# A change to a kernel

A Trainium2 kernel in raw Bass. Each change is traced through the code before it is run; then its result is given, and at the end why.

## The inputs

From the reference program:

~~~python
D_MODEL = 1024
BATCH = 1
SEQ = 512
DEPTH = 2
GRID_W = 64
CTX_LEN = 256
N_MIXERS = 2
N_CONV_LAYERS = (DEPTH + 1) // 2
N_ATTN_LAYERS = DEPTH // 2
CONV_WIDTH = 31
HEAD_DIM = 64
N_HEADS = D_MODEL // HEAD_DIM
N_KV_HEADS = N_HEADS // 4
GQA_GROUP = N_HEADS // N_KV_HEADS
QKV_DIM = (N_HEADS + 2 * N_KV_HEADS) * HEAD_DIM
WINDOW = 128
BLOCK = 128
ROPE_BASE = 10000.0
D_FF = 2816
FFN_CONV_WIDTH = 3
EPS = 1e-6
NEG = -1e30
DEPTH_2 = 1
MEM_LEN = 256
RMS_EPS = 1e-6
F_GROUPS = 8
F_GROUP_DIM = 64
F_WIDTH = F_GROUPS * F_GROUP_DIM
MLA_HEADS = 8
QK_NOPE_DIM = 64
QK_ROPE_DIM = 32
V_HEAD_DIM = 64
Q_LORA_RANK = 384
KV_LORA_RANK = 256
ROPE_THETA = 10000.0
Q_BLOCK = 128
MLA_OUT = MLA_HEADS * V_HEAD_DIM
MIX_WIDTH = F_WIDTH + MLA_OUT
IN_WIDTH = F_WIDTH + Q_LORA_RANK + KV_LORA_RANK + QK_ROPE_DIM
IN_SPLITS = (F_WIDTH, F_WIDTH + Q_LORA_RANK, F_WIDTH + Q_LORA_RANK + KV_LORA_RANK)
MEM_HEADS = 4
MEM_HEAD_DIM = D_MODEL // MEM_HEADS
N_EXPERTS = 16
CAPACITY_FACTOR = 2
def setup_inputs(seed=0):
    out = dict(first_inputs(seed))
    for name, value in second_inputs(seed + 1).items():
        if name != "x":
            out[name + "_2"] = value
    return out
def setup_inputs(seed=0):
    import zlib
    import numpy as np
    out = dict(_drawn_inputs(seed))
    spreads = {}
    factors = {'norm1_g': 3.033,
     'conv_b_pw1': 7.6,
     'conv_b_dw': 4.733,
     'conv_ln_g': 2.764,
     'conv_ln_b': 7.015,
     'conv_b_pw2': 5.133,
     'attn_sink': 64.0,
     'ffn_b_dw': 3.63,
     'g_mix_2': 4.56,
     'g_q_lat_2': 8.0,
     'g_kv_lat_2': 8.0,
     'g_mem_q_2': 8.0,
     'g_mem_kv_2': 8.0,
     'g_ffn_2': 4.058,
     'g_final_2': 8.017}
    for name, (base, spread) in spreads.items():
        noise = np.random.default_rng([zlib.crc32(name.encode()), seed]).standard_normal(out[name].shape)
        drawn = base * np.exp(spread * noise) if base else spread * noise
        out[name] = jnp.asarray(drawn.astype(out[name].dtype))
    for name, factor in factors.items():
        out[name] = (out[name] * factor).astype(out[name].dtype)
    return out
~~~

## The kernel

This version passes the check below. Parts that the changes do not touch are left out, as marked.

~~~python
import collections
import math
from contextlib import contextmanager
import numpy as np
import concourse.bass as bass
from concourse import mybir
F32 = mybir.dt.float32
F32R = mybir.dt.float32r
I32 = mybir.dt.int32
ACT = mybir.ActivationFunctionType
ALU = mybir.AluOpType
AX = mybir.AxisListType
P = 128
# ... lines 14 to 16 left out
LAT, CTX = 512, 256
# ... lines 18 to 21 left out
LAT_AT, CTX_AT = PAD, PAD + LAT + 2 * PAD
# ... lines 23 to 33 left out
RAWS, SPLITS = 4, 2
# ... lines 35 to 42 left out
LATENT, BOTH, CONTEXT = [(0, LAT)], [(0, LAT), (LAT, TOK)], [(LAT, TOK)]
# ... lines 44 to 68 left out
class Program:
    def __init__(self, nc, dram):
# ... lines 71 to 106 left out
        self.IDENT = self.keep("IDENT", [P, P], F32)
# ... lines 108 to 113 left out
        self.PS = nc.alloc_psum_tensor("PS", [P, 4, 1024], F32)
# ... lines 115 to 151 left out
        self.prog, self.at_, self.end = prog, (start + 31) // 32 * 32, end
# ... lines 153 to 176 left out
def load_ahead(prog, sp, g, i, s):
    to, u = ahead(g, i, s, RAWS)
    if to is None:
# ... lines 180 to 182 left out
    sp.dma_start(prog.RAW[:, slot, 0:to.length], to.src[u]).then_inc(prog.raw_landed[slot], 16)
def split_hi_ahead(prog, act, g, i, s):
    to, _ = ahead(g, i, s, SPLITS)
    if to is None:
# ... lines 187 to 190 left out
    act.activation(prog.WHI[:, at % SPLITS, 0:to.length], prog.RAW[:, at % RAWS, 0:to.length],
                   ACT.Copy).then_inc(prog.weights_hi, 1)
def split_lo_ahead(prog, dve, g, i, s):
    to, _ = ahead(g, i, s, SPLITS)
    if to is None:
# ... lines 196 to 199 left out
    dve.tensor_tensor(prog.WLO[:, at % SPLITS, 0:to.length], prog.RAW[:, at % RAWS, 0:to.length],
                      f32(prog.WHI[:, at % SPLITS, 0:to.length]), ALU.subtract).then_inc(prog.weights_lo, 1)
# ... lines 202 to 214 left out
def multiply(prog, pe, g, i, s, xh, xl, segments, psum_free, before=0, ready=None):
# ... lines 216 to 218 left out
    to = (before + s) % 4
    last = None
    for k in range(g.k):
# ... lines 222 to 225 left out
        for n, (w, x) in enumerate(((wh, xh), (wh, xl), (wl, xh))):
            for a, b, at in products(segments):
                last = pe.matmul(prog.PS[:, to, at:at + b - a], w, x[:, k, a:b], start=(k == 0 and n == 0),
                                 stop=(k == g.k - 1 and n == 2))
    last.then_inc(prog.unit_done, 1)
def multiply_all(prog, pe, g, xh, xl, segments, psum_free, ready, wait=lambda i, s: None, before=0):
# ... lines 232 to 253 left out
def multiply_first(prog, pe, g, xh, xl, segments, psum_free, ready, wait=lambda i, s: None, before=0):
# ... lines 255 to 270 left out
    prog.first_ring = prog.at("ADAW_0", [P, ADA_RING, 4 * 512], F32, prog.arena + 45536)
# ... lines 272 to 275 left out
def start(prog):
    loaded, consts, silu = prog.sem("loaded"), prog.sem("consts"), prog.sem("silu")
    with prog.block("start") as block:
        @block.sync
        def _(sp):
            sp.dma_start(prog.PRM[:], prog.dram["params"]).then_inc(loaded, 16)
            sp.dma_start(prog.IDENT[:], prog.dram["ident"]).then_inc(loaded, 16)
# ... lines 283 to 301 left out
class Ada:
    def __init__(self, prog, first, end, ring, rows, products=None, turned_at=None, sem=None, landed=None, begun=0):
        self.prog, self.first, self.rounds, self.begun = prog, first, end - first, begun
# ... lines 305 to 311 left out
        self.used, self.kept, self.turned = sem("ada_used"), sem("ada_kept"), sem("ada_turned")
# ... lines 313 to 323 left out
    def multiply_round(self, pe, i):
        if i >= 1:
            pe.wait_ge(self.kept, i)
        for k in range(KD):
            self.multiply_slice(pe, KD * i + k)
        self.turn_round(pe, i)
    def multiply_slice(self, pe, n):
        k, m = n % KD, n - self.begun
        pe.wait_ge(self.landed[m % self.n_slots], 16 * (m // self.n_slots + 1))
        for j in range(4):
            last = pe.matmul(self.products[n // KD][32 * j:32 * j + 32, :], self.prog.SC[:, k, :],
                             self.slots[m % self.n_slots][:, j * 512:(j + 1) * 512], start=(k == 0), stop=(k == KD - 1))
        last.then_inc(self.used, 1)
    def turn_round(self, pe, i):
        pe.wait_ge(self.kept, i + 1)
# ... lines 339 to 344 left out
    def keep_round(self, act, i):
# ... lines 346 to 348 left out
        act.activation(self.rows[:], self.products[i], ACT.Copy).then_inc(self.kept, 1)
# ... lines 350 to 353 left out
        prog = self.prog
# ... lines 355 to 376 left out
                      prog.gap_slices[gap][n][:, j * 512:(j + 1) * 512], start=(n == 0), stop=False)
def blocks(segments):
    at = 0
    for t, (a, b) in enumerate(segments):
        n = (b - a) // 4
        for j in range(4):
            yield slice(32 * j, 32 * j + 32), slice(at, at + n), slice(512 * t, 512 * t + n), a + j * n, a + (j + 1) * n
        at += n
def narrow_parts(segments):
    at = 0
    for t, (a, b) in enumerate(segments):
        n = (b - a) // 4
        yield slice(at, at + n), slice(512 * t, 512 * t + n)
        at += n
def sum_blocks(prog, pe, sums, x, segments, start, stop):
    for rows, _, cols, a, b in blocks(segments):
        last = pe.matmul(sums[rows, cols], prog.ONES[:, 0:32], x(a, b), start=start, stop=stop)
    return last
def spread_blocks(prog, pe, wide, narrow, segments):
    for rows, cols, _, a, b in blocks(segments):
# ... lines 397 to 402 stand in the diff
    def __init__(self, prog, gain, shift, segments, reg=None):
        self.prog, self.gain, self.shift, self.segments = prog, gain, shift, segments
        self.tok = tok = segments[-1][1]
        self.out_hi, self.out_lo = prog.XNH, prog.XNL
        reg = reg or prog.region(prog.tmp, prog.top)
        self.sq = reg.take("SQ", [P, 2, tok])
        self.scaled = reg.take("SCALED", [P, 2, tok])
        self.rstd = prog.PS[:, 3, 0:tok]
        width = tok // 4
        self.root_of = reg.take("ROOT", [P, width])
        self.mean = prog.PS[:, 2, :]
        self.squared, self.summed, self.root = prog.sem("squared"), prog.sem("summed"), prog.sem("root")
        self.inverted, self.rstd_done = prog.sem("inverted"), prog.sem("rstd")
        self.normed, self.full = prog.sem("normed"), prog.sem("full")
        self.hi, self.lo = prog.sem("hi"), prog.sem("lo")
    def on_scalar(self, act):
        self.statistics_on_scalar(act)
        self.chunks_on_scalar(act)
    def statistics_on_scalar(self, act, landed=lambda k: None):
        for k in range(KD):
# ... lines 423 to 427 left out
        for to, of in narrow_parts(self.segments):
            ins = act.activation(self.root_of[:, to], self.mean[:, of], ACT.Sqrt, bias=self.prog.EPSC[:, 0:1])
# ... lines 430 to 469 left out
class Squares:
    def __init__(self, prog, squares, total):
        self.prog, self.sq, self.total = prog, squares, total
        prog.squares = total
        self.tok = total.shape[-1]
        self.squared, self.added = prog.sem("x_squared"), prog.sem("x_added")
    def on_scalar(self, act, k, kept, value):
        act.wait_ge(kept, value)
# ... lines 478 to 492 left out
class PreparedNorm(Norm):
# ... lines 494 to 512 left out
    def factor_on_vector(self, dve):
# ... lines 514 to 517 left out
        dve.scalar_tensor_tensor(self.diag.rearrange("p (j t) -> p j t", t=P), self.prog.IDENT[:].unsqueeze(1).to_broadcast(wide), float(D),
                                 self.root_of.unsqueeze(2).to_broadcast(wide), ALU.mult, ALU.mult).then_inc(self.diagonal, 1)
def conv_tap(prog, dve, steps, chunk, tap, others=0):
# ... lines 521 to 528 left out
def gated_convolution(prog, g, before):
    with prog.block("pw1") as block:
        before = before(prog.region(prog.arena, prog.arena + 26624))
# ... lines 532 to 534 left out
        prog.convolved = lambda k: C[:, k, :] if k < DVE_CHUNKS else V[:, k, 0:CLEN]
# ... lines 536 to 543 left out
        psum_free, sigmoid, gated, padded = prog.sem("psum_free"), prog.sem("sigmoid"), prog.sem("gated"), prog.sem("pad")
# ... lines 545 to 549 left out
        ada = prog.conv_ada = Ada(prog, 1, 3, [ring[:, n, :] for n in range(LATER_RING)], rows, turned_at=prog.PS[:, 0, 768:960])
        late_ring = prog.late_ring = [prog.at(f"ADAL{n}", [P, 4 * 512], F32, prog.arena + at)[:]
                                      for n, at in enumerate((71392, 39392, 47584))]
        PS = prog.PS
# ... lines 554 to 629 left out
        def _(dve):
# ... lines 631 to 641 left out
            def step(i, s):
# ... lines 643 to 646 left out
                for t, a, b, at in pieces(BOTH):
                    to = (LAT_AT, CTX_AT)[t] + a - BOTH[t][0]
                    ins = dve.scalar_tensor_tensor(V[:, 2 * i + s // 2, to:to + b - a], prog.PS[:, s - 1, at:at + b - a],
# ... lines 650 to 663 left out
            for u in range(g.n):
                step(u // 4, u % 4)
                if u == FIRST_TAPS:
                    for c in range(2):
                        tap_matrix(c)
                if u == g.n - 1:
                    for c in range(2, PE_CHUNKS):
                        tap_matrix(c)
                if u >= FIRST_TAPS:
                    n = u - FIRST_TAPS
                    work(EARLY_TAPS[n * len(EARLY_TAPS) // steps:(n + 1) * len(EARLY_TAPS) // steps])
            work(LATE_TAPS)
        @block.tensor
        def _(pe):
            def wait(i, s):
                if s % 2 == 0:
                    pe.wait_ge(gated, 2 * i + s // 2 + 1)
            before.sums_on_tensor(pe)
            for n in range(ADA_RING):
                first.multiply_slice(pe, n)
# ... lines 684 to 690 stand in the diff
                pe.wait_ge(diag, c + 1)
                if c == 1:
                    pe.wait_ge(gated, 2 + g.n // 2)
                if c < 2:
                    pe.wait_ge(shifted[c], 16 * 4 * SHIFTS)
                else:
                    pe.wait_ge(conv_kept, c - 1)
                    pe.wait_ge(moved, 4 * SHIFTS * (c - 1))
                for t in range(SHIFT):
                    for (a, b, at), ps in zip(SPANS, PE_PSUM[c % 2]):
                        for j in range(4):
                            last = pe.matmul(ps[32 * j:32 * j + 32, :], DIAG[c][:, t, j, :],
                                             V4[c][:, j, at + t:at + t + b - a], start=(t == 0), stop=(t == SHIFT - 1))
                    if t == SHIFT - 1:
                        last.then_inc(convolved, 1)
                    between(c, t)
            def between(c, t):
                if (c, t) == (2, 5):
                    ada.turn_round(pe, 0)
                for n in [n for n, at in slice_at.items() if at == (c, t)]:
                    if n == KD:
                        pe.wait_ge(ada.kept, 1)
                    ada.multiply_slice(pe, n)
# ... lines 714 to 733 left out
class LayerNormSilu:
    def __init__(self, prog):
        self.prog = prog
# ... lines 737 to 742 left out
        self.ada = Ada(prog, 3, 4, prog.late_ring, rows, [prog.PS[:, 2, 0:512]], prog.PS[:, 0, 0:192], landed=prog.ada_landed)
# ... lines 744 to 752 left out
    def on_scalar(self, act):
        for to, of in narrow_parts(BOTH):
            ins = act.activation(self.narrow[:, 0, to], self.mean_sum[:, of], ACT.Copy)
        ins.then_inc(self.mean_kept, 1)
        for k in range(KD):
            act.wait_ge(self.centred, k + 1)
            if k >= 2:
                act.wait_ge(self.sq_summed, k - 1)
            for a, b, at in self.spans:
                ins = act.activation(self.tmp[:, k % 2, a:b], self.prog.convolved(k)[:, at:at + b - a], ACT.Square)
            ins.then_inc(self.squared, 1)
        act.wait_ge(self.sq_summed, KD)
        for to, of in narrow_parts(BOTH):
            ins = act.activation(self.narrow[:, 1, to], self.var[:, of], ACT.Sqrt, bias=self.prog.EPSC[:, 0:1])
        ins.then_inc(self.root, 1)
        for k in range(KD):
            act.wait_ge(self.normed, k + 1)
            if k >= 2:
                act.wait_ge(self.lo, k - 1)
            act.activation(self.full[:, k % 2, :], self.tmp[:, k % 2, :], ACT.Silu, bias=self.prog.prm("ln_b", k),
                           scale=self.prog.prm("ln_g", k)).then_inc(self.act_full, 1)
# ... lines 774 to 791 stand in the diff
            for a, b, at in self.spans:
                ins = dve.tensor_tensor(self.prog.convolved(k)[:, at:at + b - a], self.prog.convolved(k)[:, at:at + b - a], self.mean[:, a:b], ALU.subtract)
            ins.then_inc(self.centred, 1)
        conditions = self.prog.conv_ada.conditions(dve, self.conditioned, [(0, 2, 6)], [(0, 1)])
        dve.wait_ge(self.root, 1)
        dve.reciprocal(self.narrow[:, 1, :], self.narrow[:, 1, :]).then_inc(self.inverted, 1)
        dve.wait_ge(self.rstd_done, 1)
        for k in range(KD + 1):
            if k < KD:
                if k >= 2:
                    dve.wait_ge(self.act_full, k - 1)
                for a, b, at in self.spans:
                    ins = dve.tensor_tensor(self.tmp[:, k % 2, a:b], self.prog.convolved(k)[:, at:at + b - a], self.rstd[:, a:b], ALU.mult)
                ins.then_inc(self.normed, 1)
            if k >= 1:
                dve.wait_ge(self.hi, k)
                dve.tensor_tensor(self.prog.XNL[:, k - 1, :], self.full[:, (k - 1) % 2, :], f32(self.prog.XNH[:, k - 1, :]),
                                  ALU.subtract).then_inc(self.lo, 1)
        conditions.wait()
def convolution_output(prog, g, gate, bias):
    with prog.block(g.name) as block:
        norm = LayerNormSilu(prog)
        ada = norm.ada
        psum_free, scaled = prog.sem("psum_free"), prog.sem("scaled")
# ... lines 816 to 850 left out
                if u < g.n - 1:
                    split_lo_ahead(prog, dve, g, u // 4, u % 4)
                else:
                    squares.on_vector(dve, u - 1)
                    step = ada.finish(dve, [(1, 0, 2)], [(1, 0)])
                dve.wait_ge(scaled, u + 1)
                dve.tensor_tensor(prog.X[:, u, :], tmp[:, u % 2, :], prog.X[:, u, :], ALU.add).then_inc(psum_free, 1)
                if u < g.n - 1:
                    squares.on_vector(dve, u - 1)
                else:
                    split_lo_ahead(prog, dve, g, u // 4, u % 4)
            squares.on_vector(dve, g.n - 1)
            step.wait()
        @block.tensor
        def _(pe):
            norm.on_tensor(pe)
            pe.nop().then_inc(psum_free, 4)
            def ready(k):
                pe.wait_ge(norm.lo, k + 1)
                if k in (3, 6):
                    ada.multiply_slice(pe, 3 + k // 3)
# ... lines 872 to 877 stand in the diff
                if u == 6:
                    pe.wait_ge(psum_free, 4 + 5)
# ... lines 880 to 885 stand in the diff
        squares = squares_in_arena(prog, segments[-1][1])
        @block.sync
        def _(sp):
            for u in range(g.n):
                load_ahead(prog, sp, g, u // 4, u % 4)
        @block.scalar
        def _(act):
            for u in range(g.n):
                split_hi_ahead(prog, act, g, u // 4, u % 4)
                squares.on_scalar(act, u, psum_free, 4 + u + 1)
        @block.vector
        def _(dve):
            for u in range(g.n):
                if u < g.n - 1:
                    split_lo_ahead(prog, dve, g, u // 4, u % 4)
                else:
                    squares.on_vector(dve, u - 1)
                dve.wait_ge(prog.unit_done, g.base + u + 1)
                for t, (a, b) in enumerate(segments):
                    ins = dve.scalar_tensor_tensor(prog.X[:, u, a:b], prog.PS[:, u % 4, a:b], gate(u, t),
                                                   prog.X[:, u, a:b], ALU.mult, ALU.add)
                ins.then_inc(psum_free, 1)
                if u < g.n - 1:
                    squares.on_vector(dve, u - 1)
                else:
                    split_lo_ahead(prog, dve, g, u // 4, u % 4)
            squares.on_vector(dve, g.n - 1)
        @block.tensor
# ... lines 914 to 919 stand in the diff
        norm = before()
        reg = prog.region(prog.arena, prog.tmp)
        HH, HL = reg.take("HH", [P, HID, tok], F32R), reg.take("HL", [P, HID, tok], F32R)
        Y = prog.region(prog.tmp, prog.top).take("Y", [P, 4, tok])
        psum_free = prog.sem("psum_free")
        centre, silu, tap = ([prog.sem(f"{n}{grp}") for grp in range(2)] for n in ("centre", "silu", "tap"))
        hidden, hid_hi, hid_lo = ([prog.sem(f"{n}{grp}") for grp in range(2)] for n in ("hidden", "hid_hi", "hid_lo"))
        per = ups[0].n + downs[0].n
        def first(grp, down):
            return per * grp + (ups[0].n if down else 0)
        after = follow and follow(psum_free, 2 * per)
        squares = totals and totals(prog, tok)
        if squares is not None:
            ada = Ada(prog, GAP_ROUNDS[0], GAP_ROUNDS[0] + 1, prog.gap_slices[0][:2], prog.at("ADAR_5", [P, 512], F32, prog.tmp + 13056),
                      [prog.gap_products], prog.PS[:, 2, 0:192], begun=GAP_SLICES)
        def coef(grp, i, s, n):
            return prog.prm(f"ffn{layer}", (2 * HID * grp + 4 * i + s) * 4 + n)
        @block.sync
        def _(sp):
            if after is not None:
# ... lines 940 to 1031 left out
            for grp in range(2):
                dve.nop().then_inc(hid_lo[grp], 2)
            norm.on_vector(dve)
            if squares is not None:
                ada.finish(dve, [(1, 4, 6)], [(1, 1)])
            for grp in range(2):
                run_units(dve, ups[grp].n, lambda i, s: up(grp, i, s))
                run_units(dve, downs[grp].n, lambda i, s: down(grp, i, s))
            if after is not None:
                after.on_vector(dve)
            if squares is not None:
                squares.on_vector(dve, KD - 1)
        @block.tensor
        def _(pe):
            def chunk_ready(k):
                pe.wait_ge(norm.lo, k + 1)
                if squares is not None and k == KD - 1:
                    ada.turn_round(pe, 0)
            def third_slot(i, s):
                if squares is not None and isinstance(i, int) and (i, s) == (0, 2):
                    pe.wait_ge(ada.step, 1)
# ... lines 1053 to 1062 stand in the diff
                             before=first(grp, False))
                multiply_behind(prog, pe, downs[grp], HH, HL, segments, psum_free,
                                lambda k: pe.wait_ge(hid_lo[grp], 2 + k + 1), first(grp, True))
            if squares is not None:
                pe.wait_ge(psum_free, 4 + first(1, True) + KD - 1)
                multiply_gap_slices(prog, pe, 1, range(GAP_FIRST))
            if after is not None:
                after.on_tensor(pe)
def window_qkv(prog, g, before):
    with prog.block("qkv") as block:
        reg = prog.region(prog.arena, prog.top)
        QT = prog.QT = reg.take("QT", [P, KD, LAT])
        KT = prog.KT = reg.take("KT", [P, 2, TOK])
        VT = prog.VT = reg.take("VT", [P, TOK // P, KV_HEADS * HEAD_DIM])
        late = prog.region(reg.at_, prog.top)
        V = late.take("VF", [P, 2, TOK])
        prog.MASKS = reg.take("MASKS", [P, 2, 5 * BLOCK])
        AXIAL = late.take("AXIAL", [P, 2, LAT])
        ROT = late.take("ROT", [P, P])
        norm = before(late)
        behind = prog.region(late.at_, late.end)
# ... lines 1084 to 1086 left out
        PS = prog.PS
        upper = lambda slot: PS[:, slot, 512:1024]
        ada = Ada(prog, GAP_ROUNDS[1], GAP_ROUNDS[1] + 1, [ring[:, n, :] for n in range(KD - GAP_SLICES)], rows,
                  [prog.gap_products], PS[:, 2, 512:704], begun=GAP_SLICES)
        psum_free, loaded = prog.sem("psum_free"), prog.sem("loaded")
        v_turned, v_kept = prog.sem("v_turned"), prog.sem("v_kept")
        rotated, cosined, sined, roped = prog.sem("rotated"), prog.sem("cosined"), prog.sem("sined"), prog.sem("roped")
        attention = window_attention(prog, behind, psum_free, lambda u: 4 + u + 1, loaded, roped, sined, ada)
# ... lines 1095 to 1116 left out
            sp.wait_ge(loaded, 48)
        @block.tensor
        def _(pe):
            def turn_values(h):
                pe.wait_ge(psum_free, 4 + h + 1)
                for c in range(TOK // P):
                    last = pe.transpose(PS[:, h, c * P:(c + 1) * P], V[:, h, c * P:(c + 1) * P], prog.IDENT[:])
                last.then_inc(v_turned, 1)
            def rotate(r):
                if r < 2:
                    pe.wait_ge(v_kept, r + 1)
                    pe.wait_ge(loaded, 32)
                else:
                    pe.wait_ge(sined, r - 1)
                pe.wait_ge(psum_free, 4 + first_turned + r + 1)
                if r == ahead_of_end:
                    pe.wait_ge(ada.step, 1)
                    pe.wait_ge(ada.kept, ada.rounds)
                pe.matmul(rotation(r), ROT[:], tiles[r], start=True, stop=True).then_inc(rotated, 1)
            norm.sums_on_tensor(pe)
# ... lines 1137 to 1142 stand in the diff
            pe.wait_ge(ada.kept, 1)
            for u in range(2, g.n):
                if u in (4, 5):
                    pe.wait_ge(v_kept, u - 3)
                multiply(prog, pe, g, u // 4, u % 4, prog.XNH, prog.XNL, segments(u), psum_free)
                if u == 2:
                    turn_values(0)
                    turn_values(1)
                if u >= 3:
                    rotate(u - 3)
                if u == 4:
                    ada.turn_round(pe, 0)
            attention.scores(pe, 0)
            rotate(g.n - 3)
            attention.rest_on_tensor(pe)
        @block.scalar
        def _(act):
            norm.on_scalar(act)
            ada.keep_round(act, 0)
            for u in range(g.n):
# ... lines 1163 to 1187 left out
        def _(dve):
            def rope(r):
# ... lines 1190 to 1192 left out
                dve.tensor_tensor(turned[:, r % 2, :], rotation(r), AXIAL[:, 1, :], ALU.mult).then_inc(sined, 1)
                dve.wait_ge(cosined, r + 1)
                dve.wait_ge(sined, r + 1)
# ... lines 1196 to 1213 left out
def window_attention(prog, reg, psum_free, kept, loaded, roped, sined, ada):
# ... lines 1215 to 1221 left out
    PS = prog.PS
# ... lines 1223 to 1254 left out
    def scores(pe, n):
# ... lines 1256 to 1259 left out
        if n == 0:
            pe.wait_ge(psum_free, kept(9))
            pe.wait_ge(sined, 8)
# ... lines 1263 to 1272 left out
    def transposes(pe, n, some, first=0):
        if first == 0:
            pe.wait_ge(normed, 2 * n + 2)
            if n == 0:
                pe.wait_ge(psum_free, kept(10))
                pe.wait_ge(sined, 9)
        for g, group in enumerate(some, first):
# ... lines 1280 to 1282 left out
            for c in group:
                for h in range(2):
                    to = at % 2 * 512 + (2 * (c - group[0]) + h) * P
                    last = pe.transpose(PS[:, 2, to:to + P], T[:, n % BUFS, h, AT + c * P:AT + (c + 1) * P],
                                        prog.IDENT[:])
            last.then_inc(turned, 1)
    def values(pe, n):
        t, b = n // NB, n % NB
        if n == 0:
            pe.wait_ge(psum_free, kept(11))
        if n == NB:
            pe.wait_ge(sined, 10)
        if b == 0 and t >= 2:
            pe.wait_ge(out_free, t - 1)
        for g, group in enumerate(groups(n)):
            pe.wait_ge(copied, first_group[n] + g + 1)
            for c in group:
                for h, rows in enumerate(halves):
                    head = (2 * (t // 4) + h) * HEAD_DIM
                    last = pe.matmul(out(n)[rows, b * BLOCK:(b + 1) * BLOCK],
                                     prog.VT[:, chunks(n)[c], head:head + HEAD_DIM], PT[:, n % 2, c, h, :],
                                     start=(c == 0), stop=(c == len(chunks(n)) - 1))
        if b == NB - 1:
            last.then_inc(attended, 1)
# ... lines 1307 to 1312 stand in the diff
                values(pe, n - 1)
            transposes(pe, n, groups(n)[2:], 2)
# ... lines 1315 to 1320 stand in the diff
        dve.wait_ge(loaded, 48)
    def maxima(dve, n):
        dve.wait_ge(scored, n + 1)
        mask = prog.MASKS[:, 0 if n % NB == 0 else 1, 0:width(n)]
        for h in range(2):
            head = 2 * (n // NB) + h
            dve.tensor_tensor_reduce(T[:, n % BUFS, h, AT:AT + width(n)], PS[:, h, CTX:CTX + width(n)], mask,
                                     1.0, nsink[:, head:head + 1], ALU.add, ALU.min,
                                     stats[:, n % BUFS, h, 0:1]).then_inc(maxed, 1)
    def rest_on_vector(dve, behind_second):
        def normalise(n):
            for h in range(2):
                dve.wait_ge(exped, 2 * n + h + 1)
                dve.reciprocal(stats[:, n % BUFS, h, 2:3], stats[:, n % BUFS, h, 1:2]).then_inc(inverted, 1)
            for h in range(2):
                p = T[:, n % BUFS, h, AT:AT + width(n)]
                dve.wait_ge(inverted, 2 * n + h + 1)
                dve.tensor_scalar(p, p, stats[:, n % BUFS, h, 2:3], None, ALU.mult).then_inc(normed, 1)
        def keep_lo(t):
            dve.wait_ge(out_hi, t + 1)
            dve.tensor_tensor(prog.XNL[:, t, 0:LAT], out(NB * t), f32(prog.XNH[:, t, 0:LAT]),
# ... lines 1342 to 1385 left out
MEM_HEADS, MEM_DIM = 4, 256
# ... lines 1387 to 1390 left out
def mixing_input(prog, w_in, q_up, kv_up, psum_free, base):
# ... lines 1392 to 1398 left out
    prog.mix_end = reg.at_
# ... lines 1400 to 1423 left out
    PS = prog.PS
# ... lines 1425 to 1442 left out
    rotated, cosined, sined, rope_done = prog.sem("rotated"), prog.sem("cosined"), prog.sem("sined"), prog.sem("roped")
    v_turned, v_kept, butterfly = prog.sem("v_turned"), prog.sem("v_kept"), prog.sem("butterfly")
    def kept(v):
        return 4 + base + v + 1
# ... lines 1447 to 1466 left out
    def chunk_on_scalar(act, k):
        if k == 0:
            act.wait_ge(gains, 1)
        act.wait_ge(psum_free, kept(k - KD))
# ... lines 1471 to 1500 left out
    def on_tensor(pe):
# ... lines 1502 to 1522 left out
        def rotate(r):
            raw, _, v, bank = roped[r]
            pe.wait_ge(psum_free, kept(v))
            if r >= 1:
                pe.wait_ge(f_kept, 4 + r)
            pe.matmul(upper(bank), ROT[:], raw, start=True, stop=True).then_inc(rotated, 1)
# ... lines 1529 to 1537 left out
        def turn_values(p):
            pe.wait_ge(psum_free, kept(first_kv + 4 + p))
# ... lines 1540 to 1543 left out
            for t in range(LAT // P):
                last = pe.transpose(upper(2 + p % 2)[:, t * P:(t + 1) * P], V[:, p % 2, t * P:(t + 1) * P], prog.IDENT[:])
# ... lines 1546 to 1574 left out
        pe.wait_ge(psum_free, kept(first_q - 1))
        pe.wait_ge(scaled, 5)
        pe.wait_ge(sined, 1)
# ... lines 1578 to 1591 left out
    def on_scalar(act):
# ... lines 1593 to 1607 left out
        for v, (g, u) in enumerate(units_of):
# ... lines 1609 to 1619 left out
            if v in (3, 4, 5):
                for k in range(2 * v - 6, min(2 * v - 4, 5)):
                    act.wait_ge(psum_free, kept(k))
                    act.activation(SQ[:, k, :], U[:, k, :], ACT.Square).then_inc(squared, 1)
            if v >= first_q:
                act.wait_ge(prog.unit_done, g.base + u + 1)
                act.wait_ge(psum_free, kept(v - 1))
                to, by = dest(v)
                if v == first_q + 2:
                    act.wait_ge(tables_done, 2)
                act.activation(to, PS[:, v % 4, 0:LAT], ACT.Copy, scale=by).then_inc(psum_free, 1)
# ... lines 1631 to 1651 left out
    def on_gpsimd(pool):
        pool.wait_ge(tables_done, 2)
        for r, (raw, _, v, _) in enumerate(roped):
            pool.wait_ge(psum_free, kept(v))
# ... lines 1656 to 1658 left out
    def on_vector(dve):
# ... lines 1660 to 1687 left out
        def rope(r):
            _, to, _, bank = roped[r]
# ... lines 1690 to 1692 left out
            dve.tensor_tensor(turned[:, r % 2, :], upper(bank), SIN[:], ALU.mult).then_inc(sined, 1)
            dve.wait_ge(cosined, r + 1)
            dve.wait_ge(sined, r + 1)
            dve.tensor_tensor(to, part[:, r % 2, :], turned[:, r % 2, :], ALU.add).then_inc(rope_done, 1)
# ... lines 1697 to 1722 left out
        def keep_input(v):
            to, by = dest(v)
            dve.wait_ge(prog.unit_done, w_in.base + v + 1)
            dve.scalar_tensor_tensor(to, PS[:, v % 4, 0:LAT], by, RSTD[:], ALU.mult, ALU.mult).then_inc(psum_free, 1)
# ... lines 1727 to 1765 left out
def latent_attention(prog):
    with prog.block("mla") as block:
# ... lines 1768 to 1778 left out
        PS, Y = prog.PS, prog.Y
# ... lines 1780 to 1793 left out
        def _(pe):
# ... lines 1795 to 1810 left out
            def fourier(c):
                to = (banks + outs)[c]
                for r in range(4):
                    for im in range(2):
                        last = pe.matmul(to[:, r * P:(r + 1) * P], Y[:, r, im, c, :], prog.DFT[:, r, im, :],
# ... lines 1816 to 1824 left out
            def transpose(n, i):
                pe.wait_ge(exped, 4 * n + i + 1)
                bank_free(i, n)
                for c in range(LAT // P):
                    last = pe.transpose(banks[i % 2][:, c * P:(c + 1) * P], T[n % 2][:, i, c * P:(c + 1) * P], prog.IDENT[:])
                last.then_inc(turned, 1)
            def spread_factors(g, pair):
# ... lines 1832 to 1834 left out
                for b in range(NB):
                    for h in range(2):
                        i = 2 * pair + h
                        last = pe.matmul(banks[pair][64 * h:64 * h + 64, b * BLOCK:(b + 1) * BLOCK],
                                         factor[:, NB * g + b, i:i + 1].to_broadcast([P, 64]), prog.IDENT[:], start=True, stop=True)
# ... lines 1840 to 1851 left out
                            last = pe.matmul(outs[pair][64 * h:64 * h + 64, b * BLOCK:(b + 1) * BLOCK],
                                             prog.VT[:, c, head:head + V_DIM], PT[n % 2][:, 2 * pair + h, c * P:(c + 1) * P],
                                             start=(c == 0), stop=(c == LAT // P - 1))
                    if b == NB - 1:
                        last.then_inc(attended, 1)
            scores(0)
            for c in range(4):
                fourier(c)
            scores(1)
            for n in range(STEPS):
                transpose(n, 0)
                transpose(n, 1)
                if n + 2 < STEPS:
                    nope_scores(n + 2, 0)
                transpose(n, 2)
                if n + 2 < STEPS:
                    nope_scores(n + 2, 1)
                transpose(n, 3)
                if n + 2 < STEPS:
                    rope_scores(n + 2)
                if n % NB == NB - 1:
# ... lines 1873 to 1878 stand in the diff
            dve.wait_ge(zeroed, 1)
            def minima(n):
                if n >= 2:
                    dve.wait_ge(turned, 4 * (n - 2) + 4)
                for i in range(4):
                    dve.wait_ge(scored, 4 * n + i + 1)
                    dve.tensor_tensor_reduce(T[n % 2][:, i, :], strip(i), zeros[:], 1.0, 3e38, ALU.add, ALU.min,
                                             least_of[:, n % 2, i:i + 1]).then_inc(least, 1)
            def invert(n):
                dve.wait_ge(exped, 4 * n + 4)
                dve.reciprocal(factor[:, n, :], total[:, n % 2, :]).then_inc(inverted, 1)
            def scale_outs(g):
                for pair in range(2):
                    p = 2 * g + pair
                    dve.wait_ge(attended, p + 1)
                    dve.wait_ge(wide_kept, p + 1)
                    if g >= 1:
                        dve.wait_ge(out_lo, p - 1)
                    dve.tensor_tensor(SCALED[:, pair, :], outs[pair], WIDE[:, pair, :], ALU.mult).then_inc(out_scaled, 1)
            def keep_lo(g):
                for pair in range(2):
# ... lines 1900 to 1961 left out
def memory_inputs(prog, gemms):
    with prog.block("mem_in") as block:
        reg = prog.region(prog.arena, prog.top)
        QM, KM = reg.take("QM", [P, KD, LAT]), reg.take("KM", [P, KD, CTX])
        VF, VT = reg.take("VF", [P, 2, CTX]), reg.take("VT", [P, KD, CTX // P, P])
# ... lines 1967 to 1972 left out
        PS, XNH, XNL = prog.PS, prog.XNH, prog.XNL
# ... lines 1974 to 1981 left out
        psum_free = prog.sem("psum_free")
# ... lines 1983 to 1995 left out
        def kept(v):
            return 4 + v + 1
# ... lines 1998 to 2002 left out
        def _(pe):
            def turn_values(u):
                pe.wait_ge(psum_free, kept(first[2] + u))
                if u >= 1:
                    pe.wait_ge(v_kept, u)
                for c in range(CTX // P):
                    last = pe.transpose(upper(3)[:, c * P:(c + 1) * P], VF[:, u % 2, c * P:(c + 1) * P], prog.IDENT[:])
                last.then_inc(v_turned, 1)
            def scores(n):
                h, b = n // NB, n % NB
                if b == 0:
                    pe.wait_ge(psum_free, kept(first[3] + DIMS * h + 1))
# ... lines 2015 to 2020 left out
            def transposes(n):
# ... lines 2022 to 2026 left out
                for c in range(CTX // P):
                    last = pe.transpose(upper(2 + n % 2)[:, c * P:(c + 1) * P], T[:, n % RING, c * P:(c + 1) * P], prog.IDENT[:])
                last.then_inc(turned, 1)
            def values(n):
                h, b = n // NB, n % NB
                if b == 0:
                    if h < 2:
                        pe.wait_ge(psum_free, kept(first[3] + KD - 3 + 2 * h))
# ... lines 2035 to 2074 left out
        def _(act):
# ... lines 2076 to 2082 left out
            for v, (n, g, u) in enumerate(units_of):
# ... lines 2084 to 2096 left out
                if n == 0:
                    act.wait_ge(psum_free, kept(v))
# ... lines 2099 to 2101 left out
                act.wait_ge(psum_free, kept(v - 1))
                to, width, by = ((KM[:, u, :], CTX, -MEM_DIM ** -0.5), (VF[:, u % 2, :], CTX, 1.0), (QM[:, u, :], LAT, 1.0))[n - 1]
                act.activation(to, PS[:, v % 4, 0:width], ACT.Copy, scale=by).then_inc(psum_free, 1)
# ... lines 2105 to 2212 left out
    slots, before, use = [], [], []
# ... lines 2214 to 2225 left out
class Moe:
    def __init__(self, prog):
# ... lines 2228 to 2235 left out
        self.S = prog.at("SLOTS", [P, LAT // P, KEPT_ROWS * CAPACITY], F32R, ring + 32768)
        self.slots_at = ring + 32768
        kept = prog.region(self.slots_at + 16384, prog.top)
        self.RANKS = kept.take("RANKS", [P, LAT], F32R)
        self.PICK = kept.take("PICKR", [P, EXPERTS], F32R)
        self.GATE_HI = kept.take("GATEHI", [P, LAT], F32R)
        self.GATE_LO = kept.take("GATELO", [P, LAT], F32R)
        self.SLOT_T = kept.take("SLOTT", [P, LAT // P, EXPERTS])
        self.IOTA = kept.take("IOTA", [P, CAPACITY])
        self.scratch = kept.at_
        self.scratch_end = (prog.top - (EARLY - 1) * UNIT * 4) // 64 * 64
        self.R = kept.take("R", [P, KD, P])
        self.unsplit = kept.at_
# ... lines 2249 to 2255 left out
        self.slots, self.before, self.use = ring_slots(UNITS)
def memory_output(prog, g):
    moe = prog.moe
    with prog.block("router") as block:
# ... lines 2260 to 2267 left out
        psum_free, landed, gained = prog.sem("psum_free"), prog.sem("landed"), prog.sem("gained")
# ... lines 2269 to 2274 left out
        PS, E = prog.PS, slice(0, EXPERTS)
# ... lines 2276 to 2297 left out
        def _(pe):
# ... lines 2299 to 2305 left out
            def turn(n):
# ... lines 2307 to 2309 left out
                for k in range(4):
                    last = pe.transpose(spot(n)[:, k * P:(k + 1) * P], X[:, 4 * h + k, t * P:(t + 1) * P], prog.IDENT[:])
                last.then_inc(turned, 1)
            pe.nop().then_inc(psum_free, 4)
            for u in range(g.n):
                multiply(prog, pe, g, u // 4, u % 4, prog.XNH, prog.XNL, LATENT, psum_free)
                if u >= 1:
                    score(u - 1)
            score(KD - 1)
            pe.wait_ge(summed, KD - 1)
            for t in range(NT):
                last = pe.matmul(upper(1)[:, t:t + 1], SUMX[:, t * P:(t + 1) * P], prog.ONES[:, 0:1], start=True, stop=True)
            last.then_inc(meant, 1)
            pe.wait_ge(logits_kept, 1)
            for t in range(NT):
                last = pe.transpose(PS[:, 0, t * EXPERTS:(t + 1) * EXPERTS], LT[E, t * P:(t + 1) * P], prog.IDENT[E, E])
            last.then_inc(logits, 1)
            turn(0)
            turn(1)
            pe.wait_ge(probs, 1)
            for t in range(NT):
                last = pe.transpose(PS[E, 1, t * P:(t + 1) * P], L[:, t, :], prog.IDENT[:])
# ... lines 2332 to 2341 stand in the diff
                act.wait_ge(turned, n + 1)
                if n >= 2:
                    act.wait_ge(hT_lo, n - 1)
                t, h = blocks_of[n]
                act.activation(T[:, n % 2, :], spot(n), ACT.Copy, scale=RSTD[:, t:t + 1]).then_inc(scaled, 1)
                act.wait_ge(scaled, n + 1)
                act.activation(HTH[:, t, h * 512:(h + 1) * 512], T[:, n % 2, :], ACT.Copy).then_inc(hT_hi, 1)
            prog.use_table_of(act, ACT.Sqrt)
            for u in range(g.n):
                split_hi_ahead(prog, act, g, u // 4, u % 4)
                act.wait_ge(psum_free, 4 + u + 1)
                if u >= 2:
                    act.wait_ge(summed, max(u - 2, 1))
                act.activation(SQX[:, u % 2, :], X[:, u, 0:LAT], ACT.Square).then_inc(squared, 1)
            act.wait_ge(logitsT, 1)
            act.activation(LT[E, :], PS[E, 0, 512:1024], ACT.Copy).then_inc(logits_kept, 1)
            act.wait_ge(meant, 1)
            act.activation(RSTD[:], upper(1)[:, 0:NT], ACT.Sqrt, bias=prog.EPSC[:, 0:1]).then_inc(root, 1)
            prog.use_table_of(act, ACT.Exp)
            act.wait_ge(step, 3)
# ... lines 2362 to 2368 left out
            act.activation(moe.PICK[E, :], prog.IDENT[E, E], ACT.Copy)
# ... lines 2370 to 2373 left out
        def _(pool):
            for n, (t, h) in enumerate(blocks_of):
                pool.wait_ge(hT_hi, n + 1)
                to = slice(h * 512, (h + 1) * 512)
                pool.tensor_tensor(HTL[:, t, to], T[:, n % 2, :], f32(HTH[:, t, to]), ALU.subtract).then_inc(hT_lo, 1)
# ... lines 2379 to 2437 left out
def experts(prog, last_gain, out):
    moe = prog.moe
    with prog.block("moe") as block:
# ... lines 2441 to 2452 left out
        bank = lambda n: prog.PS[:, n // 2, n % 2 * 512:n % 2 * 512 + 512]
        banks = lambda n: prog.PS[:, :, :].rearrange("p s (h t) -> p (s h) t", h=2)[:, n:n + 2, :]
        A_PS, B_PS, AT_PS, BT_PS, Y_PS = (bank(n) for n in (0, 7, 1, 2, 3))
        PAIRS_PS = (banks(4), banks(6), banks(4), banks(6))
        spots = gather_spots()
        G_PS = [bank(4)[:, 0:GROUP * CAPACITY], bank(5)[:, 0:GROUP * CAPACITY]]
# ... lines 2459 to 2479 left out
        def _(pe):
# ... lines 2481 to 2500 left out
            def turn(x, ps, ready):
                for c in range(HALF_K):
                    last = pe.transpose(ps[:, c * P:(c + 1) * P], x[:, c * P:(c + 1) * P], prog.IDENT[:])
# ... lines 2504 to 2506 left out
                    pe.wait_ge(hot, e + 1)
                    pe.wait_ge(y_lo, e + 1)
                if pair >= 2:
                    pe.wait_ge(added, 4 * e + pair - 1)
                for n, y in enumerate((YH, YL)):
                    for half in range(2):
                        rows = slice(64 * half, 64 * half + 64)
                        last = pe.matmul(PAIRS_PS[pair][:, half, :], y[rows, pair * P:(pair + 1) * P], ST[rows, e % 2, :],
                                         start=(n == 0), stop=(n == 1))
                last.then_inc(scattered, 1)
            def sum_pair(pair):
                pe.wait_ge(squared, pair + 1)
                for c in range(2):
                    last = sum_blocks(prog, pe, mean, lambda a, b: SQ[:, pair, c, a:b], LATENT, pair == 0 and c == 0, pair == 3 and c == 1)
                last.then_inc(summed, 1)
            gathers = [(0, k) for k in range(KD)]
            def gather_here(e, j):
                if (e, j) in spots:
                    gathers.append(spots[e, j])
                    gather(*gathers[-1])
# ... lines 2527 to 2532 stand in the diff
            for j in range(PART):
                unit(first_gate(0) + j, j, lambda k: XS[:, 0, k, :], A_PS)
            for e in range(EXPERTS):
                if e >= 2:
                    pe.wait_ge(added, 4 * (e - 1))
                for j in range(PART):
                    unit(first_up(e) + j, j, lambda k: XS[:, e % KEPT_ROWS, k, :], B_PS)
                    if j == 1:
                        pe.wait_ge(a_kept, e + 1)
                        if e >= 1:
                            pe.wait_ge(gated, e)
                        turn(A, AT_PS, a_turned)
                    gather_here(e, j)
                if e < LAST_E:
                    for j in range(PART):
                        unit(first_gate(e + 1) + j, j, lambda k: XS[:, (e + 1) % KEPT_ROWS, k, :], A_PS)
                        if j == 1:
                            pe.wait_ge(b_kept, e + 1)
                            turn(B, BT_PS, b_turned)
                        gather_here(e, PART + j)
# ... lines 2553 to 2579 left out
        def _(act):
            def keep_rows(grp, k):
                if k % 2 == 0:
                    act.wait_ge(gathered, KD * grp + k + 1)
                    to, ps = rows_of(grp, k)
                    act.activation(to, ps, ACT.Copy, scale=gain[:, k, 0:1]).then_inc(rows_kept[0], 1)
# ... lines 2586 to 2617 left out
        def _(dve):
# ... lines 2619 to 2629 left out
            def keep_rows(grp, k):
                if k % 2 == 1:
                    dve.wait_ge(gathered, KD * grp + k + 1)
                    to, ps = rows_of(grp, k)
                    dve.tensor_scalar(to, ps, gain[:, k, 0:1], None, ALU.mult).then_inc(rows_kept[1], 1)
# ... lines 2635 to 2673 left out
    prog = Program(nc, dram)
# ... lines 2675 to 2683 left out
    prog.moe = Moe(prog)
    stages = []
    add = lambda name, f: stages.append((name, f))
# ... lines 2687 to 2702 left out
    for _, stage in stages:
# ... lines 2704 to 2836 left out
~~~

## The check

Each version is built for the chip and then run in the instruction-level simulator with its race detector on. The run must end, and the outputs must be finite and agree with the reference within bounds. A version can fail by a data race, a semaphore race, a deadlock, NaN or inf, wrong values, a read of memory that it has not written, or a refusal by the build. The simulator fills memory that was never written with NaN and refuses most reads of bytes that still belong to an earlier tile.

## Change 1, to the kernel above

~~~diff
--- before.py
+++ after.py
@@ -397,6 +397,10 @@
         pick = prog.IDENT[:, rows.start:rows.start + 1].to_broadcast([P, P])
         last = pe.matmul(wide[:, a:b], pick, narrow[:, cols], start=True, stop=True)
     return last
+def idle_products(prog, pe, bank, n):
+    to = prog.PS[:, bank // 2, bank % 2 * 512:bank % 2 * 512 + P]
+    for _ in range(n):
+        pe.matmul(to, prog.IDENT[:], prog.IDENT[:], start=True, stop=True)
 def chunks_of(pe, norm):
     return norm and (lambda k: pe.wait_ge(norm.lo, k + 1))
 class Norm:
@@ -684,7 +688,9 @@
             before.spread_on_tensor(pe)
             for n in range(ADA_RING, KD):
                 first.multiply_slice(pe, n)
+            idle_products(prog, pe, 3, 5)
             first.turn_round(pe, 0)
+            idle_products(prog, pe, 3, 9)
             pe.nop().then_inc(psum_free, g.n)
             multiply_all(prog, pe, g, prog.XNH, prog.XNL, lambda u: BOTH, psum_free, chunks_of(pe, before), wait)
             def convolve(c):
@@ -774,18 +780,25 @@
             act.wait_ge(self.act_full, k + 1)
             act.activation(self.prog.XNH[:, k, :], self.full[:, k % 2, :], ACT.Copy).then_inc(self.hi, 1)
     def on_tensor(self, pe):
+        idle_products(self.prog, pe, 6, 3)
         pe.wait_ge(self.mean_kept, 1)
         spread_blocks(self.prog, pe, self.mean, self.narrow[:, 0, :], BOTH).then_inc(self.mean_done, 1)
+        idle_products(self.prog, pe, 6, 8)
         for k in range(KD):
+            if k >= 1:
+                idle_products(self.prog, pe, 6, 1)
             pe.wait_ge(self.squared, k + 1)
             sum_blocks(self.prog, pe, self.var, lambda a, b: self.tmp[:, k % 2, a:b], BOTH,
                        k == 0, k == KD - 1).then_inc(self.sq_summed, 1)
         for n in range(2):
             self.ada.multiply_slice(pe, n)
+        idle_products(self.prog, pe, 6, 5)
         pe.wait_ge(self.inverted, 1)
         spread_blocks(self.prog, pe, self.rstd, self.narrow[:, 1, :], BOTH).then_inc(self.rstd_done, 1)
-        for n in range(2, 4):
-            self.ada.multiply_slice(pe, n)
+        self.ada.multiply_slice(pe, 2)
+        idle_products(self.prog, pe, 0, 6)
+        self.ada.multiply_slice(pe, 3)
+        idle_products(self.prog, pe, 0, 5)
     def on_vector(self, dve):
         dve.wait_ge(self.mean_done, 1)
         for k in range(KD):
@@ -872,6 +885,7 @@
             multiply_first(prog, pe, g, prog.XNH, prog.XNL, lambda u: BOTH, psum_free, ready)
             for n in range(6, KD):
                 ada.multiply_slice(pe, n)
+            idle_products(prog, pe, 6, 4)
             pe.wait_ge(ada.kept, 1)
             for u in range(2, g.n):
                 multiply(prog, pe, g, u // 4, u % 4, prog.XNH, prog.XNL, BOTH, psum_free)
@@ -880,6 +894,7 @@
                     ada.turn_round(pe, 0)
             pe.wait_ge(psum_free, 4 + g.n - 1)
             multiply_gap_slices(prog, pe, 0, range(GAP_FIRST))
+            idle_products(prog, pe, 2, 4)
 def project(prog, g, xh, xl, segments, gate):
     with prog.block(g.name) as block:
         psum_free = prog.sem("psum_free")
@@ -914,6 +929,8 @@
         def _(pe):
             pe.nop().then_inc(psum_free, 4)
             multiply_all(prog, pe, g, xh, xl, lambda u: segments, psum_free, None)
+            pe.wait_ge(psum_free, 4 + g.n - 3)
+            idle_products(prog, pe, 0, 5)
 def conv_ffn(prog, ups, downs, layer, segments, gate, before, follow=None, totals=None):
     tok = segments[-1][1]
     with prog.block("ffn") as block:
@@ -1053,10 +1070,16 @@
             norm.sums_on_tensor(pe)
             if squares is not None:
                 multiply_gap_slices(prog, pe, 0, range(GAP_FIRST, GAP_SLICES))
+            else:
+                idle_products(prog, pe, 3, 6)
             norm.spread_on_tensor(pe)
             if squares is not None:
                 for n in range(GAP_SLICES, KD):
+                    idle_products(prog, pe, 3, 4)
                     ada.multiply_slice(pe, n)
+                idle_products(prog, pe, 3, 6)
+            else:
+                idle_products(prog, pe, 3, 14)
             for grp in range(2):
                 multiply_all(prog, pe, ups[grp], prog.XNH, prog.XNL, lambda u: segments, psum_free,
                              None if grp else chunk_ready, third_slot if grp == 0 else lambda i, s: None,
@@ -1137,6 +1160,7 @@
             multiply_gap_slices(prog, pe, 1, range(GAP_FIRST, GAP_SLICES))
             norm.spread_on_tensor(pe)
             for n in range(GAP_SLICES, KD):
+                idle_products(prog, pe, 3, 6)
                 ada.multiply_slice(pe, n)
             pe.nop().then_inc(psum_free, 4)
             multiply_first(prog, pe, g, prog.XNH, prog.XNL, segments, psum_free, chunks_of(pe, norm))
@@ -1307,6 +1331,9 @@
     def rest_on_tensor(pe):
         for n in range(1, BUFS):
             scores(pe, n)
+        pe.wait_ge(psum_free, kept(10))
+        pe.wait_ge(sined, 9)
+        idle_products(prog, pe, 5, 8)
         for n in range(STEPS):
             transposes(pe, n, groups(n)[:2])
             if n >= 1:
@@ -1315,6 +1342,7 @@
             if n + BUFS < STEPS:
                 scores(pe, n + BUFS)
         values(pe, STEPS - 1)
+        idle_products(prog, pe, 4, 5)
     def prepare(dve):
         dve.tensor_scalar(nsink[:], prog.prm("sink", 0, HEADS), -1.0, None, ALU.mult).then_inc(negated, 1)
         dve.wait_ge(negated, 1)
@@ -1873,6 +1901,7 @@
                     for pair in range(2):
                         spread_factors(n // NB, pair)
                 values(n)
+            idle_products(prog, pe, 0, 7)
         @block.vector
         def _(dve):
             dve.memset(zeros[:], 0.0).then_inc(zeroed, 1)
@@ -2332,10 +2361,12 @@
             last.then_inc(rows, 1)
             for n in range(2, len(blocks_of)):
                 turn(n)
+            idle_products(prog, pe, 1, 45)
             pe.wait_ge(slots, 1)
             for t in range(NT):
                 last = pe.transpose(PS[:, 0, t * EXPERTS:(t + 1) * EXPERTS], WORK[E, t * P:(t + 1) * P], prog.IDENT[E, E])
             last.then_inc(slot_turned, 1)
+            idle_products(prog, pe, 1, 4)
         @block.scalar
         def _(act):
             def keep_turned(n):
@@ -2527,6 +2558,7 @@
             def rows_ready():
                 for by in range(2):
                     pe.wait_ge(rows_kept[by], sum(k % 2 == by for _, k in gathers))
+            idle_products(prog, pe, 1, 4)
             for k in range(KD):
                 gather(0, k)
             rows_ready()
~~~

### Trace

1. The hunks, in order.
- New `idle_products(prog, pe, bank, n)`: `n` matmuls of `IDENT` by `IDENT` into 128 columns of bank `bank` (slot `bank // 2`, half `bank % 2`). It has no increment and no wait.
- `pw1`: 5 and 9 products in bank 3, around `first.turn_round`.
- `LayerNormSilu.on_tensor`: bank 6 (3, 8, 7 times 1, then 5) and bank 0 (6 and 5). The slices 2 and 3 are unrolled.
- `convolution_output`: 4 in bank 6, then 4 in bank 2 at the end.
- `project`: a wait on `psum_free` for `4 + g.n - 3`, then 5 in bank 0.
- `conv_ffn`: bank 3 around `spread_on_tensor` in the `else` branch, and after it in the squares branch.
- `window_qkv`: 6 in bank 3 before each late slice.
- `window_attention`: waits `kept(10)` and `sined` 9, then 8 in bank 5; 5 in bank 4 at the end.
- `latent_attention`: 7 in bank 0 at the end.
- Router: 45 and 4 in bank 1.
- `experts`: 4 in bank 1 at the start.

2. Is the instruction legal? `IDENT` is `[P, P]` F32 and both operands are in SBUF. `to` is 128 fp32 columns at offset 0 or 512 of a 1024-column slot, so 512 bytes inside one 2 KiB bank. `start=True` clears bits over that whole bank, by the Trainium skill's PSUM page. The test everywhere is twofold: no other engine reading that bank, and no open accumulation group in it or live result in the 128 columns written. `IDENT` is loaded in the `start` block. The operand question closes.

3. Can the products upset a semaphore? They increment nothing. The TensorE page says matmuls complete in program order, so a following `then_inc` still means its own producer. The `for n in range(2, 4)` loop becomes slice 2, slice 3: same order, same `used` counts. Closed.

4. `pw1`, bank 3 = slot 1, columns 512:640. The printed `Norm` uses `PS[:, 2, :]` for the mean and `PS[:, 3, 0:tok]` for rstd, which are banks 4 to 7. Unit 1 writes slot 1 afterwards on the same engine. Is bank 3 the product bank of `first`? If it were, the scalar copy `keep_round` would race with the first 5. The constructor of `first` and the default `products` are left out, so this remains open. Nothing printed puts it there.

5. `LayerNormSilu`. The addresses of `mean_sum`, `mean`, `var` and `rstd` are left out. What the waits imply: slices 0 and 1 go to `PS[:, 2, 0:512]` (bank 4) right after the `var` sums, before scalar's Sqrt is awaited, so `var` cannot occupy bank 4. `mean` and `rstd` need 768 columns each, a whole slot pair. Bank 6 is idle-written until `inverted`, then rstd is spread; afterwards only bank 0 is used. That fits rstd in slot 3 and mean in slot 0.
With that layout, is bank 0 still read by vector? Vector subtracts `self.mean` for all `k`, then waits for `root`, then increments `inverted`; the PE passes `inverted` before bank 0. Root itself needs every `squared`, each after `centred`. So the mean is dead. Under this layout the bank 6 products precede the rstd spread on the same queue. The layout itself is not printed.

6. `convolution_output`, 4 in bank 6 after `multiply_first`. Who last reads slot 3? Vector's multiply by `self.rstd`. `ready(k)` waits `norm.lo` for `k + 1`; at `k = 7` that is `lo >= 8`, after vector's `normed` for chunk 7 on its FIFO. `multiply_first` takes units 0 and 1, since the loop resumes at `range(2, g.n)`; unit 3 overwrites slot 3 later. Closed.
At the end, bank 2 is slot 1 lower. The wait `psum_free >= 4 + 8 - 1 = 11` covers units 0 to 6, so unit 5 (slot 1) is drained: vector's add waits `scaled` before it increments. Unit 7 is in slot 3. `gap_products` must not be bank 2, because four products would erase partial sums.

7. Where can `gap_products` be? In `window_qkv` units 0 and 1 run before `pe.wait_ge(ada.kept, 1)` and units from 2 on run after it. The same pattern surrounds the `PS[:, 2, 0:512]` products in `convolution_output`. The wait for unit 6, a slot 2 unit, before the first gap slices points to slot 2 as well. That keeps the partial sums out of banks 2 and 3. The definition is left out, so this is an inference, but it agrees with every printed wait.

8. `project`. With `g.n = 8` the wait is for 9 = 4 + 4 + 1, so unit 4 has been drained. Units 0 and 4 are the only slot 0 units. Units 5, 6 and 7 live in slots 1, 2 and 3. Vector reads `PS[:, u % 4, a:b]` and increments on its last segment. Can the wait hang? All units are already issued, so vector reaches it. Closed.

9. `conv_ffn`. Second-layer branch: 6 in bank 3 between the sums and the spread. The base `Norm` has its sums in slot 2 and rstd in slot 3, so slot 1 is untouched; the first unit to use it comes later on the PE. In the squares branch the 4 products alternate with slices of the open gap group; a different bank leaves its bits alone. `PreparedNorm`'s own sums bank is left out, but in the squares branch the products follow the spread, by which time the PE has consumed a diagonal derived from those sums. `window_qkv` is the same case.

10. `window_attention`, bank 5. Prior users include the rotations and the Ada turned strip `PS[:, 2, 512:704]`. The strip is released by `pe.wait_ge(ada.step, 1)` inside `rotate(ahead_of_end)`. The added waits are two of those that `transposes(pe, 0, ...)` makes before writing both halves of slot 2, `kept(10) = 15` and `sined` 9. Do they deadlock? The PE has already issued every unit and `rotate(g.n - 3)`, and neither wait depends on `transposes`. Scores use slots 0 and 1. Closed.

11. Bank 4 at the end. `values(15)` waits `copied` for every group of the last block, so no copy still reads slot 2. Output lies elsewhere: values at `n == 0` waits `kept(11)`, the slot 3 unit. Closed.

12. `latent_attention`, bank 0. The last WIDE copies and output scalings may be running. Is bank 0 one of `banks` or `outs`? If so, a race with scalar's `wide_kept` copy or vector's `scale_outs` follows. If it is a score strip, `minima` copied it to `T` before `exped`, which the PE awaited in `transpose(7, 3)`. The map is left out; four strips, two banks and two outs fill eight banks.

13. Router, bank 1: `PS[E, 0, 512:1024]` is read by scalar, then `logits_kept` is awaited by the PE before the turns. The slot transposes use bank 0 and `rows` bank 2. `spot(n)` is left out. The final 4 fall in bank 1, with scalar or vector reading bank 0. `experts`: bank 1 is `AT_PS`, first written later by `turn(A, AT_PS, a_turned)` on the same queue; gathers use banks 4 and 5. Closed.

14. Weighing. Every place with a printed bank map closes. The open ones include bank 3 against `first`, the `LayerNormSilu` layout, bank 0 in `latent_attention` and `spot(n)`; the printed waits speak for free banks or are silent. The riskiest printed access is bank 0 after the rstd spread, closed by `pe.wait_ge(self.inverted, 1)` if the mean lies there. The forecast is a pass; a failure would most likely be a PSUM race in an unprinted bank.

Verdict before the run: it passes the check (chance of passing: 79 in 100).

### Result

The version passed the check. It also gave the right result on a Trainium2 chip.

## Why change 1 passed

A near version failed with a data race:

~~~text
PsumBankConflict: PSUM bank conflict (core 0): PE WRITE(PS) and the earlier DVE READ(PS) both use PSUM bank 0, partitions 0-31, and nothing orders them: the earlier instruction is DVE instruction #261 and engine PE is only synchronized with DVE instructions through #258.
Prior Instruction I-2449 : DVE TensorTensor wait:S[ada_turned_2]>=1 out=[dt.float32@MOD1_61_set:[[96, 128], [1, 32]]] in=[dt.float32@PS_set+96:[[4096, 128], [1, 32]], dt.float32@PRM_55_set+160:[[1019, 128], [1, 32]]] op=AluOpType.add  update:S[ada_step_2]++1
[cut]
~~~

From that version to this one:

~~~diff
--- before.py
+++ after.py
@@ -895,5 +895,5 @@
             pe.wait_ge(psum_free, 4 + g.n - 1)
             multiply_gap_slices(prog, pe, 0, range(GAP_FIRST))
-            idle_products(prog, pe, 0, 4)
+            idle_products(prog, pe, 2, 4)
 def project(prog, g, xh, xl, segments, gate):
     with prog.block(g.name) as block:
@@ -1332,6 +1332,7 @@
         for n in range(1, BUFS):
             scores(pe, n)
-            idle_products(prog, pe, 7, 4)
-        idle_products(prog, pe, 7, 4)
+        pe.wait_ge(psum_free, kept(10))
+        pe.wait_ge(sined, 9)
+        idle_products(prog, pe, 5, 8)
         for n in range(STEPS):
             transposes(pe, n, groups(n)[:2])
~~~

The change adds matmuls whose results nobody reads, so it holds only if each lands in a bank that no other engine is still reading and that holds no live sum. The closest call is the end of `convolution_output`. There PE has passed only `pe.wait_ge(psum_free, 4 + g.n - 1)`, which is 11: the initial 4 plus units 0 to 6.

On vector, `ada.finish(dve, [(1, 0, 2)], [(1, 0)])` comes after unit 6's increment and before unit 7's. The wait therefore does not cover it. It reads the turned strip, built as `prog.PS[:, 0, 0:192]`, which is bank 0.

The near version put `idle_products(prog, pe, 0, 4)` there. Its message names a DVE read at `PS_set+96`, 32 columns wide, waiting on `ada_turned_2` and updating `ada_step_2`. It is instruction #261, while PE is synchronized only through #258. The link to this `finish` call is read from the code.

`idle_products(prog, pe, 2, 4)` writes the lower half of slot 1. That slot's last unit is 5, whose add waits on `scaled` and is inside the 11. The deciding rule, no two engines on one PSUM bank without order, comes from the message and the Trainium skill's PSUM page. The move from bank 7 to bank 5 in attention is not named by the message; whether bank 7 alone would fail is not run.

The trace in hindsight. The forecast was right. Step 6 decided it: 11 covers units 0 to 6, so slot 1 is drained. It did not mention that `ada.finish` still reads bank 0 there, the hazard the near version met.

Step 11 is false in "`values(15)` waits `copied`": with 16 heads, two per `t`, and 512 / 128 = 4 blocks, the last block is 31. Its conclusion stands.

Steps 4, 5, 7, 12 and 13 rested partly on left-out bank maps (`first`, the layer norm's buffers, `gap_products`, the attention strips, `spot(n)`), and step 9 on `PreparedNorm`'s sums bank. The pass shows no conflict or lost sum there in the simulator; the chip run gave right results too.

To carry over. When filler matmuls are added to a PSUM bank, list every other engine's reads of that bank, side readers such as a turned strip included, and check that a wait PE has already passed covers the last one. A wait counting unit drains does not cover a read issued between two of those increments if it counts only up to the first of them.
